# A change to a kernel

A Trainium2 kernel in Tile. Each change is traced through the code before it is run; then its result is given, and at the end why.

## The inputs

From the reference program:

~~~python
D_MODEL = 1024
BATCH = 1
SEQ = 512
DEPTH = 2
CHUNK = 64
Q_BLOCK = 128
ATT_HEADS = 8
ATT_HEAD_DIM = 64
IDX_HEADS = 8
IDX_DIM = 64
TOPK_MAX = 256
ROPE_THETA = 500000.0
ROPE_FRACTION_DIV = 4
GLA_HEADS = 4
GLA_DK = 128
GLA_DV = 256
GLA_GATE_RANK = 16
GLA_TAU = 16.0
D_FF = 2816
CONV_WIDTH = 3
LN_EPS = 1e-5
DN_ALPHA = (2.0 * DEPTH) ** 0.25
DN_BETA = (8.0 * DEPTH) ** -0.25
ATT_WIDTH = ATT_HEADS * ATT_HEAD_DIM
IDXQ_WIDTH = IDX_HEADS * IDX_DIM
GLA_K_WIDTH = GLA_HEADS * GLA_DK
GLA_V_WIDTH = GLA_HEADS * GLA_DV
IN_SPLITS = (ATT_WIDTH, ATT_WIDTH, ATT_WIDTH,
             IDXQ_WIDTH, IDX_DIM, IDX_HEADS,
             GLA_K_WIDTH, GLA_K_WIDTH, GLA_V_WIDTH, GLA_GATE_RANK, GLA_V_WIDTH,
             D_MODEL, D_MODEL)
IN_WIDTH = sum(IN_SPLITS)
kernel_name = "hybrid_dsa_gla_convffn_deepnorm"
F32 = jnp.float32
_drawn_inputs = setup_inputs
def setup_inputs(seed: int = 0) -> dict:
    key = jax.random.key(seed)
    ks = jax.random.split(key, 20)
    L, D = DEPTH, D_MODEL
    nrm = lambda k, shape, s: jax.random.normal(k, shape, F32) * s
    x = jax.random.normal(ks[0], (BATCH, SEQ, D), F32)
    offs = jax.random.randint(ks[1], (BATCH, 1), 0, 64) * CHUNK
    positions = (offs + jnp.arange(SEQ, dtype=jnp.int32)[None, :]).astype(jnp.int32)
    return {
        "x": x,
        "positions": positions,
        "w_in": nrm(ks[2], (L, D, IN_WIDTH), D ** -0.5),
        "gla_w_gate": nrm(ks[3], (L, GLA_GATE_RANK, GLA_K_WIDTH), GLA_GATE_RANK ** -0.5),
        "gla_b_gate": nrm(ks[4], (L, GLA_K_WIDTH), 0.1) + 1.0,
        "gla_norm_g": 1.0 + nrm(ks[5], (L, GLA_V_WIDTH), 0.02),
        "p_attn": nrm(ks[6], (L, ATT_WIDTH, D), ATT_WIDTH ** -0.5),
        "p_gla": nrm(ks[7], (L, GLA_V_WIDTH, D), GLA_V_WIDTH ** -0.5),
        "w_mix_out": nrm(ks[8], (L, D, D), DN_BETA * D ** -0.5),
        "b_mix_out": nrm(ks[9], (L, D), 0.02),
        "ln1_g": 1.0 + nrm(ks[10], (L, D), 0.02),
        "ln1_b": nrm(ks[11], (L, D), 0.02),
        "w_up": nrm(ks[12], (L, D, 2 * D_FF), D ** -0.5),
        "conv_w": nrm(ks[13], (L, CONV_WIDTH, 2 * D_FF), CONV_WIDTH ** -0.5),
        "conv_b": nrm(ks[14], (L, 2 * D_FF), 0.02),
        "w_down": nrm(ks[15], (L, D_FF, D), DN_BETA * D_FF ** -0.5),
        "ln2_g": 1.0 + nrm(ks[16], (L, D), 0.02),
        "ln2_b": nrm(ks[17], (L, D), 0.02),
    }
def setup_inputs(seed=0):
    import zlib
    import numpy as np
    out = dict(_drawn_inputs(seed))
    spreads = {}
    factors = {'gla_w_gate': 3.309, 'gla_b_gate': 6.229, 'gla_norm_g': 8.0, 'conv_b': 5.879}
    for name, (base, spread) in spreads.items():
        noise = np.random.default_rng([zlib.crc32(name.encode()), seed]).standard_normal(out[name].shape)
        drawn = base * np.exp(spread * noise) if base else spread * noise
        out[name] = __import__('jax').numpy.asarray(drawn.astype(out[name].dtype))
    for name, factor in factors.items():
        out[name] = (out[name] * factor).astype(out[name].dtype)
    return out
~~~

## The kernel

This version passes the check below. Parts that the changes do not touch are left out, as marked.

~~~python
import math
from contextlib import ExitStack
import numpy as np
import concourse.bass as bass
import concourse.bacc as bacc
import concourse.tile as tile
from concourse import mybir
from concourse.masks import make_identity
F32 = mybir.dt.float32
F32R = mybir.dt.float32r
I32 = mybir.dt.int32
AF = mybir.ActivationFunctionType
ALU = mybir.AluOpType
PSUM = bass.MemoryType.PSUM
DRAM = bass.MemoryType.DRAM
D, S, L = 1024, 512, 2
KT = D // 128
TB = S // 128
HEADS, HD = 8, 64
GH, DK, DV = 4, 128, 256
RANK = 16
FF = 2816
NF = FF // 128
TOPK = 128
EPS = 1e-5
ALPHA = (2.0 * L) ** 0.25
IK0 = 32
NSM = IK0 + 64 + 8
THETA = 500000.0
NEG = -1e30
OUT_OF_REACH = -1e38
TAKEN = -3e38
ROPED = ("iq", "aq", "ak")
TM_CHUNKS = ["iq", "gk", "gv0", "gv1", "aq", "ak", "av"]
COL = {"aq": 0, "ak": 512, "av": 1024, "iq": 1536, "ik": 2048, "iw": 2112, "gq": 2120, "gk": 2632,
       "gv0": 3144, "gv1": 3656, "glr": 4168, "gr": 4184, "ga": 5208, "gb": 6232}
FM = {"gq": 0, "gr": 4, "ga": 12, "gb": 20, "pgla": 28, "up": 36}
NFM = 36 + 2 * NF
KA = 14
def two_pi_parts():
    parts, rest = [], 2 * math.pi
    for _ in range(3):
        m, e = math.frexp(rest)
        c = math.floor(m * 4096) / 4096 * 2.0 ** e
        parts.append(c)
        rest -= c
    parts.append(float(np.float32(rest)))
    return parts
class Trunk:
    def __init__(self, ctx, tc, a, out):
        self.tc, self.nc, self.a, self.out = tc, tc.nc, a, out
        pool = lambda n, b, **k: ctx.enter_context(tc.tile_pool(name=n, bufs=b, **k))
# ... lines 53 to 68 left out
    def name(self, p):
        self.uid += 1
        return f"{p}{self.uid}"
    def u(self, dt=F32R, shape=(128, 2, 512)):
        return self.big.tile(list(shape), dt, name=self.name("u"), tag="u")
    def h(self, tag="h", bufs=None):
        return self.half.tile([128, 512], F32, name=self.name(tag), tag=tag, bufs=bufs)
    def small(self, shape, dt=F32, tag="s", bufs=None):
        return self.tiny.tile(list(shape), dt, name=self.name(tag), tag=tag, bufs=bufs)
    def mid(self):
        return self.lay.tile([128, 2, 256], F32R, name=self.name("mid"), tag="mid", bufs=3)
    def bank(self, pool):
        return pool.tile([128, 512], F32, name=self.name("ps"), tag="ps")
    def spawn(self, gen, rate=1):
        t = [gen, rate, False]
        self.tasks.append(t)
        return t
    def step(self, t):
        try:
            next(t[0])
        except StopIteration:
            t[2] = True
            self.tasks.remove(t)
    def tick(self):
        for t in list(self.tasks):
            for _ in range(t[1]):
                if not t[2]:
                    self.step(t)
    def finish(self, *ts):
        while any(not t[2] for t in ts):
            for t in ts:
                if not t[2]:
                    self.step(t)
    def plan(self, key, src, n=1024):
        self.seq.append((key, src, n))
    def pump(self, ahead, parts=None):
        while self.nsp < len(self.seq) and len(self.ready) < ahead:
            key, src, n = self.seq[self.nsp]
            self.nsp += 1
            raw = self.wraw.tile([128, n], F32, name=self.name("raw"), tag="raw")
            self.nc.sync.dma_start(raw.rearrange(src[1], **src[2]) if src[1] else raw, src[0])
            w = self.wsp.tile([128, 2, n], F32R, name=self.name("w"), tag="w")
            with self.tc.high_priority():
                for c in parts or (slice(0, n),):
                    self.split(w[:, 0, c], w[:, 1, c], raw[:, c])
            self.ready.append((key, w))
    def weight(self, key, keep=0):
        self.pump(4 + keep)
        k, w = self.ready.pop(0)
        assert k == key, (k, key)
        return w
    def split(self, hi, lo, src):
        first = self.nc.scalar.copy(hi, src)
        self.nc.vector.tensor_sub(lo, src, hi.bitcast(F32))
        return first
    def mm3(self, out, lh, ll, rh, rl, start, stop, high_first=False):
        mm = self.nc.tensor.matmul
        if high_first:
            mm(out, lh, rh, start=start, stop=False)
            mm(out, ll, rh, start=False, stop=False)
            mm(out, lh, rl, start=False, stop=stop)
            return
        mm(out, lh, rl, start=start, stop=False)
        mm(out, ll, rh, start=False, stop=False)
        mm(out, lh, rh, start=False, stop=stop)
    def fm_tile(self, w, tok=(0, S), ps=None):
        if ps is None:
            ps = self.bank(self.acc)
        t0, t1 = tok
        for k in range(KT):
            self.mm3(ps[:, t0:t1], w[:, 0, k * 128:(k + 1) * 128], w[:, 1, k * 128:(k + 1) * 128],
                     self.xT[:, k, 0, t0:t1], self.xT[:, k, 1, t0:t1], k == 0, k == KT - 1)
            if k % 2:
                self.tick()
        return ps
    def tm_chunk(self, l, chunk, evac, k_outer=False):
        ps = [self.bank(self.acc) for _ in range(TB)]
        for g in range(4):
            w = self.weight((l, chunk, g)).rearrange("p z (k n) -> p z k n", k=2)
            def mm(tb, kk):
                k, c = 2 * g + kk, slice(tb * 128, (tb + 1) * 128)
                self.mm3(ps[tb], self.xT[:, k, 0, c], self.xT[:, k, 1, c], w[:, 0, kk], w[:, 1, kk],
                         k == 0, k == KT - 1, k_outer and not g)
            if k_outer:
                for tb in range(TB):
                    mm(tb, 0)
            for tb in range(TB):
# ... lines 156 to 158 left out
                if g == 3:
                    with self.tc.high_priority():
                        evac(tb, ps[tb])
    def fm_chunk(self, l, chunk, evac, t0=0):
        ps = [self.bank(self.acc) for _ in range(4)]
        for g in range(4):
            w = self.weight((l, chunk, g)).rearrange("p z (k n) -> p z k n", k=2)
            for m in range(4):
                c = slice(m * 128, (m + 1) * 128)
                for kk in range(2):
                    k = 2 * g + kk
                    self.mm3(ps[m][:, t0:], w[:, 0, kk, c], w[:, 1, kk, c], self.xT[:, k, 0, t0:],
                             self.xT[:, k, 1, t0:], k == 0, k == KT - 1)
                self.tick()
                if g == 3:
                    with self.tc.high_priority():
                        evac(m, ps[m])
    def after(self, prev, fn, *a, **k):
        if prev is None:
            return fn(*a, **k)
        with self.tc.issue_after(getattr(prev, "ins", prev)):
            return fn(*a, **k)
    def constants(self):
        nc = self.nc
        c = self.cst
        self.ident = c.tile([128, 128], F32, name="ident")
        make_identity(nc, self.ident)
        trif = self.h()
        nc.gpsimd.memset(trif[:, :128], 1.0 / 16)
        nc.gpsimd.affine_select(trif[:, :128], trif[:, :128], pattern=[[-1, 128]], base=-1, channel_multiplier=1,
                                compare_op=ALU.is_ge, fill=0.0)
        nc.gpsimd.memset(trif[64:128, 0:64], 0.0)
        nc.gpsimd.memset(trif[:, 128:262], 0.0)
        nc.gpsimd.memset(trif[0:64, 134:135], 1.0 / 16)
        nc.gpsimd.memset(trif[64:128, 135:136], 1.0 / 16)
        self.tri = c.tile([128, 128], F32R, name="tri")
        nc.vector.tensor_copy(self.tri, trif[:, :128])
        self.ends = c.tile([128, 134], F32R, name="ends")
        nc.vector.tensor_copy(self.ends, trif[:, 128:262])
        self.nhalf = c.tile([128, 16], F32, name="nhalf")
        nc.gpsimd.memset(self.nhalf, -0.5)
        self.bias0 = c.tile([128, 128], F32, name="bias0")
        nc.gpsimd.memset(self.bias0, 0.0)
        nc.gpsimd.memset(self.bias0[0:64, 64:128], NEG)
    def rope_tables(self, prev):
        nc, c = self.nc, self.cst
        v = nc.vector
        pi_ = c.tile([128, TB], I32, name="posi")
        self.after(prev, nc.scalar.dma_start, pi_, self.a["positions"])
        pf = self.small([128, TB, 1], tag="pf", bufs=1)
        v.tensor_copy(pf[:, :, 0], pi_)
        inv = self.small([128, 8], tag="inv", bufs=1)
        for i in range(8):
            v.memset(inv[:, i:i + 1], float(np.float32(THETA ** (-i * 2.0 / 16))))
        sh = [128, TB, 8]
        ang, n, kh, kl, r = (self.h()[:, :TB * 8].rearrange("p (t i) -> p t i", t=TB) for _ in range(5))
        v.tensor_tensor(ang, pf.to_broadcast(sh), inv.unsqueeze(1).to_broadcast(sh), ALU.mult)
        magic = 1.5 * 2.0 ** 23
        v.tensor_scalar(n, ang, 1.0 / (2 * math.pi), magic, op0=ALU.mult, op1=ALU.add)
        v.tensor_scalar(n, n, magic, None, op0=ALU.subtract)
        v.tensor_scalar(kh, n, magic * 512, None, op0=ALU.add)
        v.tensor_scalar(kh, kh, magic * 512, None, op0=ALU.subtract)
        v.tensor_sub(kl, n, kh)
        src = ang
        for p in two_pi_parts():
            v.scalar_tensor_tensor(r, kh, -p, src, op0=ALU.mult, op1=ALU.add)
            v.scalar_tensor_tensor(r, kl, -p, r, op0=ALU.mult, op1=ALU.add)
            src = r
        lim = 3.14159250259
        v.tensor_scalar(r, r, lim, -lim, op0=ALU.min, op1=ALU.max)
        self.cos2 = c.tile([128, TB, 1, 16], F32, name="cos2")
        self.sin2 = c.tile([128, TB, 1, 16], F32, name="sin2")
        nc.scalar.activation(self.sin2[:, :, 0, 8:16], r, AF.Sin)
        nc.scalar.activation(kh, r, AF.Sin, scale=0.5)
        v.tensor_scalar(self.sin2[:, :, 0, 0:8], self.sin2[:, :, 0, 8:16], -1.0, None, op0=ALU.mult)
        v.tensor_mul(kl, kh, kh)
        for j in range(2):
            v.tensor_scalar(self.cos2[:, :, 0, j * 8:j * 8 + 8], kl, -2.0, 1.0, op0=ALU.mult, op1=ALU.add)
    def table_task(self):
        nc = self.nc
        self.ropeT = self.cst.tile([128, 2, S], F32, name="ropeT")
        sh = [128, TB, 8, 8]
        for _ in range(8):
            yield
        for z, parts in enumerate(((self.cos2, 0, 1), (self.sin2, 1, 0))):
            t = self.h()
            tv = t.rearrange("p (t r h) -> p t r h", t=TB, h=HEADS)
            for j in range(2):
                src = parts[0][:, :, 0, 8 * parts[1 + j]:8 * parts[1 + j] + 8]
                nc.vector.tensor_copy(tv[:, :, 8 * j:8 * j + 8], src.unsqueeze(3).to_broadcast(sh))
            yield
            ps = self.bank(self.tps)
            for tb in range(TB):
                nc.tensor.transpose(ps[:, tb * 128:(tb + 1) * 128], t[:, tb * 128:(tb + 1) * 128], self.ident)
            nc.scalar.copy(self.ropeT[:, z], ps)
            yield
    def rope(self, x, tb, heads):
        v = self.nc.vector
        sh = [128, heads, 16]
        cs, sn = self.cos2[:, tb].to_broadcast(sh), self.sin2[:, tb]
        p = self.small([128, heads, 16], tag="ra", bufs=1)
        q = self.small([128, heads, 16], tag="rb", bufs=1)
        v.tensor_mul(p, x[:, :, 0:16], cs)
        half = [128, heads, 8]
        v.tensor_mul(q[:, :, 0:8], x[:, :, 8:16], sn[:, :, 0:8].to_broadcast(half))
        v.tensor_mul(q[:, :, 8:16], x[:, :, 0:8], sn[:, :, 8:16].to_broadcast(half))
        v.tensor_add(x[:, :, 0:16], p, q)
    def layer_consts(self, l, prev=None):
        nc, a = self.nc, self.a
        raw = self.h()
        nc.gpsimd.memset(raw[:96], 0.0)
        for r in (0, 32, 64):
            prev = self.after(prev, nc.scalar.dma_start, raw[r:r + RANK + 1, :], a["w_gate"][l])
        self.wgate_raw = raw
        self.normg = self.lay.tile([128, 8], F32, name=self.name("ng"), tag="ng")
        prev = self.after(prev, nc.scalar.dma_start, self.normg, a["norm_g"][l])
        self.convw = self.lay.tile([128, 2 * NF, 3], F32, name=self.name("cw"), tag="cw")
        prev = self.after(prev, nc.scalar.dma_start, self.convw, a["conv_w"][l])
        self.convb = self.lay.tile([128, 2 * NF], F32, name=self.name("cb"), tag="cb")
        prev = self.after(prev, nc.scalar.dma_start, self.convb, a["conv_b"][l])
    def row(self, name, l):
        t = self.u(F32, (128, 1024))
        self.nc.scalar.dma_start(t, self.a[name][l:l + 1, :].to_broadcast([128, 1024]))
        return t
    def rstd_steps(self, var, n, wait=0):
        v = self.nc.vector
        ve, r, t = (self.small([128, 16], tag="rs")[:, :n] for _ in range(3))
        v.tensor_scalar(ve, var, EPS, None, op0=ALU.add)
        self.nc.gpsimd.tensor_tensor(r, ve, self.nhalf[:, :n], ALU.pow)
        for _ in range(wait):
            yield
        v.tensor_mul(t, r, r)
        v.tensor_mul(t, t, ve)
        v.tensor_scalar(t, t, -0.5, 1.5, op0=ALU.mult, op1=ALU.add)
        v.tensor_mul(r, r, t)
        return r
    def rstd(self, var, n):
        try:
            next(self.rstd_steps(var, n))
        except StopIteration as e:
            return e.value
    def plan_all(self, l):
        a = self.a
        P = self.plan
        fm = lambda m: P((l, "fm", m), (a["w_fm"][l, m], None))
        small = lambda: P((l, "small"), (a["w_small"][l], None), KT * NSM)
        for c in self.order[l]:
            if c == "small":
                small()
            elif c.startswith("gq"):
                fm(FM["gq"] + int(c[2:]))
            else:
                for g in range(4):
                    P((l, c, g), (a["w_tm"][l, TM_CHUNKS.index(c), g], None))
# ... lines 313 to 341 left out
    def do_small(self, l, pool):
        nc = self.nc
        w = self.weight((l, "small")).rearrange("p z (k m) -> p z k m", k=KT)
        ps = self.bank(pool)
        for k in range(KT):
            self.mm3(ps[:NSM], w[:, 0, k], w[:, 1, k], self.xT[:, k, 0], self.xT[:, k, 1], k == 0, k == KT - 1)
        self.sm = self.h()
        nc.scalar.copy(self.sm[:NSM], ps[:NSM])
        gl = self.gl
        nc.scalar.copy(gl[:RANK], ps[:RANK])
        nc.scalar.copy(gl[64:64 + RANK], ps[:RANK])
        nc.vector.tensor_sub(gl[32:32 + RANK], ps[:RANK], gl[:RANK].bitcast(F32))
        raw = self.wgate_raw
        self.wgate = self.h("r", 2).bitcast(F32R)
        nc.scalar.copy(self.wgate[:96], raw[:96])
        nc.vector.tensor_sub(self.wgate[64:96], raw[64:96], self.wgate[64:96].bitcast(F32))
    def decay_task(self):
        nc = self.nc
        self.dec = self.lay.tile([128, GH, 8], F32, name=self.name("dec"), tag="dec")
        ab, mn = [self.u(F32) for _ in range(2)], [self.u(F32) for _ in range(2)]
        last = None
        act = nc.scalar.activation
        for i in range(2):
            for j in range(2):
                tb = 2 * i + j
                z = self.bank(self.sps)
                nc.tensor.matmul(z, self.gl[:96, tb * 128:(tb + 1) * 128], self.wgate[:96],
                                 start=True, stop=True)
                act(ab[i][:, j], z, AF.Abs)
                nc.vector.tensor_scalar(mn[i][:, j], z, 0.0, None, op0=ALU.min)
                yield
            last = self.after(last, act, ab[i], ab[i], AF.Exp, scale=-1.0)
        tot = self.bank(self.tps)
        self.expE = [self.u(F32) for _ in range(2)]
        def parts(tb):
            lt = self.u()
            self.split(lt[:, 0], lt[:, 1], mn[tb // 2][:, tb % 2])
            return lt
        last = self.after(last, act, ab[0], ab[0], AF.Ln, bias=1.0)
        nc.vector.tensor_sub(mn[0][:, 0], mn[0][:, 0], ab[0][:, 0])
        ahead = parts(0)
        nc.vector.tensor_sub(mn[0][:, 1], mn[0][:, 1], ab[0][:, 1])
        last = self.after(last, act, ab[1], ab[1], AF.Ln, bias=1.0)
        nc.vector.tensor_sub(mn[1], mn[1], ab[1])
        for _ in range(9):
            yield
        for tb in range(TB):
            lt = ahead
            if tb < TB - 1:
                ahead = parts(tb + 1)
            e = self.bank(self.sps)
            for z in (1, 0):
                nc.tensor.matmul(e, self.tri, lt[:, z], start=z == 1, stop=z == 0)
            for z in (1, 0):
                nc.tensor.matmul(tot, self.ends[:, 6 - 2 * tb:134 - 2 * tb], lt[:, z], start=tb == 0 and z == 1,
                                 stop=tb == TB - 1 and z == 0)
            last = self.after(last, act, self.expE[tb // 2][:, tb % 2], e, AF.Exp)
            yield
            yield
        t = self.h()
        nc.scalar.copy(t[:32], tot[:32])
        ps = self.bank(self.tps)
        for h in range(GH):
            nc.tensor.transpose(ps[:, h * 32:(h + 1) * 32], t[:32, h * DK:(h + 1) * DK], self.ident[:32, :32])
        act(self.dec, ps[:, :GH * 32].rearrange("p (h c) -> p h c", h=GH)[:, :, :8], AF.Exp)
        yield
    def ik_task(self):
        nc = self.nc
        yield
        ps = self.bank(self.tps)
        for tb in range(TB):
            nc.tensor.transpose(ps[:, tb * 128:tb * 128 + NSM], self.sm[:NSM, tb * 128:(tb + 1) * 128],
                                self.ident[:NSM, :NSM])
        t = self.h()
        tv = t.rearrange("p (t f) -> p t f", t=TB)
        nc.scalar.copy(tv[:, :, 0:NSM - IK0], ps.rearrange("p (t f) -> p t f", t=TB)[:, :, IK0:NSM])
        self.iw = self.small([128, TB, HEADS], tag="iw", bufs=1)
        nc.vector.tensor_scalar(self.iw, tv[:, :, 64:64 + HEADS], HEADS ** -0.5, None, op0=ALU.mult)
        yield
        for tb in range(TB):
            self.rope(tv[:, tb, 0:64].unsqueeze(1), tb, 1)
        nc.vector.tensor_copy(tv[:, :, 64:128], tv[:, :, 0:64])
        yield
        ps = self.bank(self.tps)
        for tb in range(TB):
            nc.tensor.transpose(ps[:, tb * 128:(tb + 1) * 128], tv[:, tb], self.ident)
        self.ikT = self.u()
        self.split(self.ikT[:, 0], self.ikT[:, 1], ps)
        yield
    def staged(self, dr, late=False, cut=0):
        nc = self.nc
        v = nc.vector
        rows = dr.rearrange("(z m p) n -> m p z n", z=2, m=4)
        held = []
        def write(m, src):
            t = self.u()
            self.split(t[:, 0, cut:], t[:, 1, cut:], src[:, cut:])
            nc.gpsimd.dma_start(rows[m][:, :, cut:], t[:, :, cut:].bitcast(F32))
        def turn(src):
            self.finish(self.tables)
            x, y = self.h(), self.h()
            c = slice(cut, S)
            v.tensor_mul(x[:, c], src[:, c], self.ropeT[:, 0, c])
            v.tensor_mul(y[:64, c], src[64:, c], self.ropeT[64:, 1, c])
            v.tensor_mul(y[64:, c], src[:64, c], self.ropeT[:64, 1, c])
            v.tensor_add(x[:, c], x[:, c], y[:, c])
            return x
        def later(raw):
            x = turn(raw)
            yield
            write(0, x)
            yield
        def evac(m, ps):
            if m == 0 and late:
                raw = self.h()
                nc.scalar.copy(raw, ps)
                self.rotation = later(raw)
            elif m == 0:
                held.append(turn(ps))
            else:
                write(m, ps)
                if m == 1 and held:
                    write(0, held[0])
        return evac
    def load_task(self, dr, dst, low=None, cut=0):
        rows = dr.rearrange("(q h) n -> q h n", h=HEADS)
        load = self.nc.gpsimd.dma_start
        if low is not None:
            yield from self.rotation
        for _ in range(4):
            yield
        for hp in range(4):
            src = rows[:, 2 * hp:2 * hp + 2]
            t = self.u()
            if low is None:
                load(t[:, :, cut:].bitcast(F32), src[:, :, cut:])
            else:
                lo = self.u()
                for j in range(2):
                    load(t[64 * j:64 * j + 64].bitcast(F32), src[:64])
                    load(lo[64 * j:64 * j + 64].bitcast(F32), src[64:])
                low.append(lo)
            yield
            yield
            dst.append(t)
        for _ in range(2):
            yield
    def headwise(self, ps):
        t = self.u(F32R, (128, HEADS, 2, 64))
        self.split(t[:, :, 0], t[:, :, 1], ps.rearrange("p (h d) -> p h d", h=HEADS))
        return t.rearrange("p h z d -> p h (z d)")
    def mm2(self, out, q, k, kl):
        mm = self.nc.tensor.matmul
        mm(out, q, k, start=True, stop=False)
        mm(out, q, kl, start=False, stop=True)
    def index_task(self, iqT, deps):
        for d in deps:
            while not d[2]:
                yield
        nc = self.nc
        score = {}
        for qb in range(TB - 1, 0, -1):
            n = 128 * (qb + 1)
            sc = self.lay.tile([128, n], F32, name=self.name("sc"), tag=f"sc{qb}")
            score[qb] = sc
            q = slice(qb * 128, (qb + 1) * 128)
            for h in range(HEADS):
                ps = self.bank(self.sps)
                self.mm2(ps[:, :n], iqT[h // 2][:, h % 2, q], self.ikT[:, 0, :n], self.ikT[:, 1, :n])
                t = self.h("r", 2)
                nc.scalar.activation(t[:, :n], ps[:, :n], AF.Relu, scale=HD ** -0.5)
                w = self.iw[:, qb, h:h + 1]
                if h == 0:
                    nc.vector.tensor_scalar(sc, t[:, :n], w, None, op0=ALU.mult)
                else:
                    nc.vector.scalar_tensor_tensor(sc, t[:, :n], w, sc, op0=ALU.mult, op1=ALU.add)
                yield
            nc.vector.memset(sc[0:64, n - 64:n], OUT_OF_REACH)
        self.bias = {0: self.bias0}
        for qb in range(TB - 1, 0, -1):
            sc = score[qb]
            for r in range(TOPK // 8):
                m8 = self.small([128, 8], tag="m8")
                nc.vector.max(m8, sc)
                nc.vector.match_replace(sc, m8, sc, TAKEN)
                yield
            nc.vector.tensor_scalar(sc, sc, -2e38, NEG, op0=ALU.is_gt, op1=ALU.mult)
            self.bias[qb] = sc
            yield
    def scan_task(self, h0):
        while h0 and 0 not in self.read_done:
            yield
        nc = self.nc
        hs = (h0, h0 + 1)
        on = [self.u(F32, (128, 2, 2, DV)) for _ in range(2)]
        mv = self.small([128, TB, 2, 2], tag="mv")
        states = [self.h().rearrange("p (h v) -> p h v", h=2) for _ in range(2)]
        halves = (slice(0, 64), slice(64, 128))
        def update(tb):
            kd, gv = self.kd[tb], self.gv[h0 // 2][tb]
            kv = [self.bank(self.tps).rearrange("p (h v) -> p h v", h=2) for _ in halves]
            for i, h in enumerate(hs):
                kc, col = slice(h * DK, (h + 1) * DK), slice(i * DV, (i + 1) * DV)
                for n, (x, y) in enumerate(((0, 1), (1, 0), (0, 0))):
                    for p, o in zip(halves, kv):
                        nc.tensor.matmul(o[:, i], kd[p, x, kc], gv[p, y, col], start=n == 0, stop=n == 2)
            ss = []
            for j, o in enumerate(kv):
                c = 2 * tb + j
                with self.tc.high_priority():
                    t = self.u(F32R, (128, 2, 2, DV))
                    if c == 0:
                        self.split(t[:, 0], t[:, 1], o)
                        nc.vector.tensor_copy(states[1], o)
                    else:
                        old, state = states[c % 2], states[1 - c % 2]
                        for i, h in enumerate(hs):
                            nc.vector.scalar_tensor_tensor(state[:, i], old[:, i], self.dec[:, h, c:c + 1], o[:, i],
                                                           op0=ALU.mult, op1=ALU.add)
                        self.split(t[:, 0], t[:, 1], state)
                    ss.append(t)
            return ss
        def read(tb, j, ss):
            q, p = slice(tb * 128, (tb + 1) * 128), halves[j]
            o = self.bank(self.sps).rearrange("p (h v) -> p h v", h=2)
            for i, h in enumerate(hs):
                gq = self.gq[h]
                self.mm3(o[:, i], gq[:, 0, q], gq[:, 1, q], ss[:, 0, i], ss[:, 1, i], True, True)
            nc.scalar.copy(on[tb // 2][p, tb % 2], o[p])
            if j:
                for i in range(2):
                    bs = self.small([128, 6], tag="bs")
                    nc.vector.bn_stats(bs, on[tb // 2][:, tb % 2, i])
                    nc.vector.bn_aggr(mv[:, tb, i], bs)
        for tb in range(TB):
            ss = update(tb)
            for j in range(2):
                for _ in range(3 - j):
                    yield
                read(tb, j, ss[j])
            yield
        self.read_done.add(h0)
        yield
        r = yield from self.rstd_steps(mv[:, :, :, 1].rearrange("p t h -> p (t h)"), 2 * TB, 2)
        shift = self.small([128, 2 * TB], tag="sh", bufs=2)
        nc.vector.scalar_tensor_tensor(shift, mv[:, :, :, 0].rearrange("p t h -> p (t h)"), -1.0, r, op0=ALU.mult,
                                       op1=ALU.mult)
        yield
        for tb in range(TB):
            for i in range(2):
                x, j = on[tb // 2][:, tb % 2, i], 2 * tb + i
                nc.scalar.activation(x, x, AF.Identity, scale=r[:, j:j + 1], bias=shift[:, j:j + 1])
                yield
        for i, h in enumerate(hs):
            self.on[h] = [on[tb // 2][:, tb % 2, i] for tb in range(TB)]
    def softmax_steps(self, h, qT, kT, out):
        nc = self.nc
        hp = h // 2
        wide, slim = self.u(F32, (128, 1024)), self.h()
        at = {0: slim[:, 256:384], 1: slim[:, :256], 2: wide[:, 512:896], 3: wide[:, :512]}
        for qb in range(TB):
            n = 128 * (qb + 1)
            q = slice(qb * 128, (qb + 1) * 128)
            ps = self.bank(self.sps)
            k = kT[hp][:, h % 2, :n]
            nc.tensor.matmul(ps[:, :n], qT[hp][:, h % 2, q], k, start=True, stop=False)
            nc.tensor.matmul(ps[:, :n], self.ql[hp][:, h % 2, q], k, start=False, stop=True)
            lg = at[qb]
            mx = self.small([128, 4], tag="mx")
            nc.vector.tensor_tensor_reduce(out=lg, in0=ps[:, :n], in1=self.bias[qb], scale=1.0, scalar=TAKEN,
                                           op0=ALU.add, op1=ALU.max, accum_out=mx[:, 0:1])
            nc.vector.tensor_scalar(mx[:, 1:2], mx[:, 0:1], -(HD ** -0.5), None, op0=ALU.mult)
            nc.scalar.activation(lg, lg, AF.Exp, bias=mx[:, 1:2], scale=HD ** -0.5, accum_out=mx[:, 2:3])
            nc.vector.reciprocal(mx[:, 3:4], mx[:, 2:3])
            nc.vector.tensor_scalar(lg, lg, mx[:, 3:4], None, op0=ALU.mult)
            out.append(lg)
            yield
    def values_steps(self, h, P, V):
        nc = self.nc
        hp, p = h // 2, slice(64 * (h % 2), 64 * (h % 2) + 64)
        if h % 2 == 0:
            self.attnT[hp] = self.u()
        at = self.attnT[hp]
        PT = []
        for sb in range(TB):
            if sb == 0:
                pt = self.u()
            elif sb == 1:
                pt = self.lay.tile([128, 2, 384], F32R, name=self.name("pt"), tag="pt1")
            else:
                pt = self.mid()[:, :, :S - sb * 128]
            ps = self.bank(self.tps)
            for qb in range(sb, TB):
                nc.tensor.transpose(ps[:, qb * 128:(qb + 1) * 128], P[qb][:, sb * 128:(sb + 1) * 128], self.ident)
            self.split(pt[:, 0], pt[:, 1], ps[:, sb * 128:])
            PT.append(pt)
            yield
        ps = self.bank(self.sps)
        mm = nc.tensor.matmul
        for sb in range(TB):
            out, v, last = ps[:, sb * 128:], V[sb][:, h], sb == TB - 1
            if not sb:
                mm(out, v, PT[sb][:, 0], start=True, stop=False)
            mm(out[:64], v[:, :64], PT[sb][:, 1], start=False, stop=False)
            if sb:
                mm(out, v, PT[sb][:, 0], start=False, stop=last)
        low = self.h()
        nc.scalar.copy(low[:64], ps[64:])
        nc.vector.tensor_add(low[p], ps[:64], low[:64])
        self.split(at[p, 0], at[p, 1], low[p])
        yield
    def attention_task(self, qT, kT, V, deps):
        for d in deps:
            while not d[2]:
                yield
        prev = None
        for h in range(HEADS):
            while len(kT) <= h // 2:
                yield
            P = []
            yield from self.softmax_steps(h, qT, kT, P)
            if prev:
                yield from self.values_steps(h - 1, prev, V)
            prev = P
        yield from self.values_steps(HEADS - 1, prev, V)
    def gr_tile(self, l, k):
        if k % 2 == 0:
            self.gr.append(self.u(F32))
        self.nc.scalar.copy(self.gr[k // 2][:, k % 2], self.fm_tile(self.weight((l, "fm", FM["gr"] + k))))
    def gated_task(self):
        nc = self.nc
# ... lines 673 to 694 left out
        ya = self.bank(self.acc)
        w = self.wpa[:, :, m % 2]
        for k in range(4):
            self.mm3(ya, w[:, 0, k], w[:, 1, k], self.attnT[k][:, 0], self.attnT[k][:, 1], k == 0, k == 3)
        nc.vector.tensor_mul(sa, ya, sa)
        self.sa[m] = sa
    def merge_b(self, l, m):
        nc = self.nc
        yb = self.bank(self.acc)
        w = self.weight((l, "fm", FM["pgla"] + m))
        for k in range(KT):
            c = slice(k * 128, (k + 1) * 128)
            self.mm3(yb, w[:, 0, c], w[:, 1, c], self.oT[k][:, 0], self.oT[k][:, 1], k == 0, k == KT - 1)
        gb = self.fm_tile(self.weight((l, "fm", FM["gb"] + m)))
        sb = self.h()
        nc.scalar.activation(sb, gb, AF.Sigmoid)
        nc.vector.tensor_mul(sb, yb, sb)
        nc.vector.tensor_add(sb, self.sa[m], sb)
        mg = self.u()
        self.split(mg[:, 0], mg[:, 1], sb)
        self.merged.append(mg)
    MERGE = ["a0", "a1", "b0", "a2", "b1", "a3", "b2", "a4", "b3", "a5", "b4", "a6", "b5", "a7", "b6", "b7"]
    def norm_task(self, tb, g, b, wait):
        nc = self.nc
        x = self.x[tb]
        bs = self.small([128, 2, 6], tag="bs2")
        for j in range(2):
            nc.vector.bn_stats(bs[:, j], x[:, j * 512:(j + 1) * 512])
        mv = self.small([128, 2], tag="mv2")
        nc.vector.bn_aggr(mv, bs)
        r = self.rstd(mv[:, 1:2], 1)
        for j in range(2):
            c = slice(j * 512, (j + 1) * 512)
            nc.vector.scalar_tensor_tensor(x[:, c], x[:, c], mv[:, 0:1], g[:, c], op0=ALU.subtract, op1=ALU.mult)
            nc.vector.scalar_tensor_tensor(x[:, c], x[:, c], r, b[:, c], op0=ALU.mult, op1=ALU.add)
        for _ in range(wait):
            yield
        for j in range(2):
            ps = self.bank(self.tps)
            for k in range(4):
                nc.tensor.transpose(ps[:, k * 128:(k + 1) * 128], x[:, (4 * j + k) * 128:(4 * j + k + 1) * 128],
                                    self.ident)
            xt = self.xT[:, 4 * j:4 * j + 4, :, tb * 128:(tb + 1) * 128]
            self.split(xt[:, :, 0], xt[:, :, 1], ps.rearrange("p (k t) -> p k t", k=4))
            yield
    def norm_out(self, tb, g, b):
        nc = self.nc
        x = self.x[tb]
        cs = [slice(256 * j, 256 * j + 256) for j in range(4)]
        bs = self.small([128, 4, 6], tag="bs4", bufs=2)
        with self.tc.high_priority():
            for j, c in enumerate(cs):
                nc.vector.bn_stats(bs[:, j], x[:, c])
            mv = self.small([128, 2], tag="mv2")
            nc.vector.bn_aggr(mv, bs)
            ve, r, t = (self.small([128, 16], tag="rs")[:, :1] for _ in range(3))
            nc.vector.tensor_scalar(ve, mv[:, 1:2], EPS, None, op0=ALU.add)
            prev = nc.gpsimd.tensor_tensor(r, ve, self.nhalf[:, :1], ALU.pow)
        for c in (slice(0, 512), slice(512, 1024)):
            nc.vector.scalar_tensor_tensor(x[:, c], x[:, c], mv[:, 0:1], g[:, c], op0=ALU.subtract, op1=ALU.mult)
        nc.vector.tensor_mul(t, r, r)
        nc.vector.tensor_mul(t, t, ve)
        nc.vector.tensor_scalar(t, t, -0.5, 1.5, op0=ALU.mult, op1=ALU.add)
        nc.vector.tensor_mul(r, r, t)
        for j, c in enumerate(cs):
            nc.vector.scalar_tensor_tensor(x[:, c], x[:, c], r, b[:, c], op0=ALU.mult, op1=ALU.add)
            (nc.scalar if j % 2 else nc.sync).dma_start(self.out[tb * 128:(tb + 1) * 128, c], x[:, c])
        yield
    def mixer(self, l):
        nc = self.nc
        iqT, qT, kT, V = [], [], [], {}
        self.ql = []
        dr = {c: self.dram.tile([2 * 4 * 128, S], F32, name=f"{c}{l}") for c in ROPED}
        self.kd, self.gv, self.gq, self.on = {}, {0: {}, 1: {}}, {}, {}
        scans, self.read_done = [], set()
        self.gl = self.u(F32R, (128, 512))
        nc.gpsimd.memset(self.gl[:96].bitcast(F32), 1.0)
        nc.gpsimd.memset(self.gl[32:64].bitcast(F32), 0.0)
        idx = dct = ikt = None
        if l == 0:
            self.tables = self.spawn(self.table_task())
        else:
            self.gq_halves(l)
        self.attnT = {}
        for c in self.order[l]:
            if c == "small":
                self.do_small(l, self.sps)
                ikt = self.spawn(self.ik_task())
                dct = self.spawn(self.decay_task())
            elif c == "iq":
                self.fm_chunk(l, c, self.staged(dr[c], cut=128), 128)
                iqt = self.spawn(self.load_task(dr[c], iqT, cut=128))
                idx = self.spawn(self.index_task(iqT, [ikt, iqt]))
            elif c == "gk":
                def evac(tb, ps):
                    self.finish(dct)
                    t = self.expE[tb // 2][:, tb % 2]
                    nc.vector.tensor_mul(t, ps, t)
                    self.kd[tb] = self.u()
                    self.split(self.kd[tb][:, 0], self.kd[tb][:, 1], t)
                self.tm_chunk(l, c, evac)
            elif c.startswith("gq"):
                if l == 0:
                    h = int(c[2:])
                    self.keep_gq(h, self.fm_tile(self.weight((l, "fm", FM["gq"] + h))))
            elif c.startswith("gv") or c == "av":
                dst = V if c == "av" else self.gv[int(c[2])]
                def evac(tb, ps):
                    if c == "av":
                        dst[tb] = self.headwise(ps)
                    else:
                        dst[tb] = self.u()
                        self.split(dst[tb][:, 0], dst[tb][:, 1], ps)
                self.tm_chunk(l, c, evac, k_outer=c == self.order[0][0] and l == 0)
            else:
                self.fm_chunk(l, c, self.staged(dr[c], late=c == "aq"))
                self.spawn(self.load_task(dr[c], *((qT, self.ql) if c == "aq" else (kT,))))
            if c == ("gk", "gv0")[l] or c == "gv1":
                scans.append(self.spawn(self.scan_task(2 * len(scans))))
        self.finish(*scans)
        att = self.spawn(self.attention_task(qT, kT, V, [idx]), 2)
        self.gr, self.oT, self.sa, self.merged = [], [], {}, []
        for k in range(8):
            self.gr_tile(l, k)
        self.finish(att)
        gated = self.spawn(self.gated_task(), 2)
        for what, m in self.MERGE:
            if what + m == "a4":
                bo = self.row("b_mix_out", l)
            if what == "a":
                self.merge_a(l, int(m))
            else:
                self.finish(gated)
                self.merge_b(l, int(m))
        self.x = []
        for tb in range(TB):
            t = self.u(F32, (128, 1024))
            nc.scalar.dma_start(t, self.a["x"][tb * 128:(tb + 1) * 128, :] if l == 0 else self.xs[tb])
            self.x.append(t)
        g, b = self.row("ln1_g", l), self.row("ln1_b", l)
        for tb in range(TB):
            nc.vector.scalar_tensor_tensor(self.x[tb], self.x[tb], ALPHA, bo, op0=ALU.mult, op1=ALU.add)
        self.closing(l, "wout", self.merged, 0, KT, lambda tb: self.norm_task(tb, g, b, (5, 5, 6, 11)[tb]))
    def keep_gq(self, h, ps):
        t = self.u()
        self.nc.scalar.mul(t[:, 0], ps, DK ** -0.5)
        self.nc.vector.scalar_tensor_tensor(t[:, 1], ps, DK ** -0.5, t[:, 0].bitcast(F32), op0=ALU.mult,
                                            op1=ALU.subtract)
        self.gq[h] = t
    def gq_halves(self, l):
        ws, pss = [], [self.bank(self.acc) for _ in range(GH)]
        for tok in ((0, 256), (256, 512)):
            self.finish(*self.norms[tok[0] // 128:tok[1] // 128])
            for h in range(GH):
                if not tok[0]:
                    ws.append(self.weight((l, "fm", FM["gq"] + h)))
                self.fm_tile(ws[h], tok, pss[h])
                if tok[0]:
                    with self.tc.high_priority():
                        self.keep_gq(h, pss[h])
    def closing(self, l, key, src, k0, k1, norm):
        nc = self.nc
        def mm(ps, tb, k, w, f=slice(0, 512)):
            c = slice(tb * 128, (tb + 1) * 128)
            w = w.rearrange("p z (k n) -> p z k n", k=2)[:, :, :, f]
            for kk in range(2):
                self.mm3(ps[:, f], src[k + kk][:, 0, c], src[k + kk][:, 1, c], w[:, 0, kk], w[:, 1, kk], k + kk == k0,
                         k + kk == k1 - 1)
        def add(ps, tb, n):
            f = slice(n * 512, (n + 1) * 512)
            nc.vector.tensor_add(self.x[tb][:, f], ps, self.x[tb][:, f])
        self.norms = []
        ps = [self.bank(self.acc) for _ in range(TB)]
# ... lines 868 to 875 left out
        for tb in range(TB):
# ... lines 877 to 884 left out
            else:
                for k in range(k0, k1, 2):
                    if not tb:
                        ws[k] = self.weight((l, key, 1, k))
                    mm(ps, tb, k, ws[k])
# ... lines 890 to 893 left out
    def conv(self, m, ps):
        nc = self.nc
        c = self.h()
        w = self.convw
        nc.scalar.activation(c, ps, AF.Identity, scale=w[:, m, 2:3], bias=self.convb[:, m:m + 1])
        nc.vector.scalar_tensor_tensor(c[:, 1:], ps[:, :S - 1], w[:, m, 1:2], c[:, 1:], op0=ALU.mult, op1=ALU.add)
        nc.vector.scalar_tensor_tensor(c[:, 2:], ps[:, :S - 2], w[:, m, 0:1], c[:, 2:], op0=ALU.mult, op1=ALU.add)
        return c
# ... lines 902 to 914 left out
    def ffn(self, l):
# ... lines 916 to 919 left out
        for tok in ((0, 256), (256, 512)):
            self.finish(*self.norms[tok[0] // 128:tok[1] // 128])
            for m in range(4):
                if not tok[0]:
                    ws.append(self.weight((l, "fm", FM["up"] + m)))
                self.fm_tile(ws[m], tok, pss[m])
# ... lines 926 to 947 left out
        if l < L - 1:
            self.xs = {}
            for tb in range(TB):
                self.xs[tb] = self.dram.tile([128, D], F32, name=f"xs{tb}")
                nc.scalar.dma_start(self.xs[tb], self.x[tb])
    def run(self):
# ... lines 954 to 956 left out
        ps = self.bank(self.sps)
        for _ in range(8):
            nc.tensor.matmul(ps, warm[:, 0, :128], warm[:, 0], start=True, stop=True)
        nc.scalar.copy(warm[:, 1, :8], warm[:, 0, :8].bitcast(F32))
        for l in range(L):
            self.plan_all(l)
        self.xT = self.cst.tile([128, KT, 2, S], F32R, name="xT")
        raws = [self.u(F32) for _ in range(4)]
        with self.tc.high_priority():
            key, src, n = self.seq[0]
            self.nsp = 1
            raw = self.wraw.tile([128, n], F32, name=self.name("raw"), tag="raw")
            w = self.wsp.tile([128, 2, n], F32R, name=self.name("w"), tag="w")
            for k in range(2):
                c = slice(512 * k, 512 * k + 512)
                nc.sync.dma_start(raws[0][:, k], self.a["xT"][k])
                nc.sync.dma_start(raw[:, c], src[0][:, c])
                self.split(self.xT[:, k, 0], self.xT[:, k, 1], raws[0][:, k])
                self.split(w[:, 0, c], w[:, 1, c], raw[:, c])
            self.ready.append((key, w))
            for g in range(1, 4):
# ... lines 978 to 1012 left out
def kernel(**inputs):
    from concourse.bass_utils import run_bass_kernel_spmd as _run
    arrays = layout(inputs)
    nc = bacc.Bacc("TRN2", target_bir_lowering=False, num_devices=1)
    a = {k: nc.dram_tensor("in_" + k, v.shape, mybir.dt.from_np(v.dtype), kind="ExternalInput").ap()
         for k, v in arrays.items()}
    out = nc.dram_tensor("out_0", (S, D), F32, kind="ExternalOutput").ap()
    with tile.TileContext(nc) as tc, ExitStack() as ctx:
        Trunk(ctx, tc, a, out).run()
    r = _run(nc, [{"in_" + k: v for k, v in arrays.items()}], core_ids=[0])
    return r.results[0]["out_0"].reshape(1, S, D)
~~~

## The check

Each version is built for the chip and then run in the instruction-level simulator with its race detector on. The run must end, and the outputs must be finite and agree with the reference within bounds. A version can fail by a data race, a semaphore race, a deadlock, NaN or inf, wrong values, a read of memory that it has not written, or a refusal by the build. The simulator fills memory that was never written with NaN and refuses most reads of bytes that still belong to an earlier tile. Tile gives a tile its slot at its first write; tiles of one tag take their slots in the order in which the code first writes them, while other ready work may be reordered; a deadlock over slots is found when the kernel is built.

## Change 1, to the kernel above

~~~diff
--- before.py
+++ after.py
@@ -238,7 +238,7 @@
         nc = self.nc
         self.ropeT = self.cst.tile([128, 2, S], F32, name="ropeT")
         sh = [128, TB, 8, 8]
-        for _ in range(8):
+        for _ in range(14):
             yield
         for z, parts in enumerate(((self.cos2, 0, 1), (self.sin2, 1, 0))):
             t = self.h()
@@ -454,7 +454,7 @@
         def evac(m, ps):
             if m == 0 and late:
                 raw = self.h()
-                nc.scalar.copy(raw, ps)
+                nc.scalar.copy(raw[:, cut:], ps[:, cut:])
                 self.rotation = later(raw)
             elif m == 0:
                 held.append(turn(ps))
@@ -466,8 +466,9 @@
     def load_task(self, dr, dst, low=None, cut=0):
         rows = dr.rearrange("(q h) n -> q h n", h=HEADS)
         load = self.nc.gpsimd.dma_start
-        if low is not None:
-            yield from self.rotation
+        if self.rotation:
+            turning, self.rotation = self.rotation, None
+            yield from turning
         for _ in range(4):
             yield
         for hp in range(4):
@@ -582,11 +583,12 @@
             yield
         self.read_done.add(h0)
         yield
-        r = yield from self.rstd_steps(mv[:, :, :, 1].rearrange("p t h -> p (t h)"), 2 * TB, 2)
+        r = yield from self.rstd_steps(mv[:, :, :, 1].rearrange("p t h -> p (t h)"), 2 * TB, 5)
         shift = self.small([128, 2 * TB], tag="sh", bufs=2)
         nc.vector.scalar_tensor_tensor(shift, mv[:, :, :, 0].rearrange("p t h -> p (t h)"), -1.0, r, op0=ALU.mult,
                                        op1=ALU.mult)
-        yield
+        for _ in range(4):
+            yield
         for tb in range(TB):
             for i in range(2):
                 x, j = on[tb // 2][:, tb % 2, i], 2 * tb + i
@@ -763,7 +765,7 @@
     def mixer(self, l):
         nc = self.nc
         iqT, qT, kT, V = [], [], [], {}
-        self.ql = []
+        self.ql, self.rotation = [], None
         dr = {c: self.dram.tile([2 * 4 * 128, S], F32, name=f"{c}{l}") for c in ROPED}
         self.kd, self.gv, self.gq, self.on = {}, {0: {}, 1: {}}, {}, {}
         scans, self.read_done = [], set()
@@ -782,7 +784,7 @@
                 ikt = self.spawn(self.ik_task())
                 dct = self.spawn(self.decay_task())
             elif c == "iq":
-                self.fm_chunk(l, c, self.staged(dr[c], cut=128), 128)
+                self.fm_chunk(l, c, self.staged(dr[c], True, 128), 128)
                 iqt = self.spawn(self.load_task(dr[c], iqT, cut=128))
                 idx = self.spawn(self.index_task(iqT, [ikt, iqt]))
             elif c == "gk":
~~~

### Trace

1. The hunks in order.
   - `table_task`: 8 leading yields become 14. It touches `ropeT` (cst), two "h" tiles and tps banks.
   - `staged.evac`: the late copy is narrowed to `raw[:, cut:]`, an "h" tile fed from an acc bank.
   - `load_task`: the test on `low` becomes a test on `self.rotation`, which is then cleared.
   - `scan_task`: the `rstd_steps` wait goes from 2 to 5, and one yield becomes four. It touches tags "rs", "mv" and "sh".
   - `mixer`: `self.rotation = None` is set at the start of each layer.
   - `iq`: `staged(dr[c], True, 128)`, so the rotation of block 0 is late with cut 128.

2. Table delay. Could a reader meet `ropeT` before it exists? Its only printed reader is `turn`, which starts with `self.finish(self.tables)`. That loop steps the task until its flag is set, whether 8 or 14 yields remain. For iq, `turn` now runs inside `later`, inside `load_task`, inside `tick`. Stepping a generator that is already running would raise an error, but `table_task` calls neither `tick` nor `finish`, so it is suspended at that point. `tick` iterates over `list(self.tasks)` and tests `t[2]`, so a task removed by the nested `finish` is skipped. In layer 1 the flag is already true. Closed.

3. Narrowed copy, cut = 128. `raw[:, 128:512]` is written and `raw[:, 0:128]` never is. `turn` uses `c = slice(cut, S)` for every access: `src[:, c]`, `src[64:, c]`, `src[:64, c]`. `x` is written and read on `c`. For `y`, halves `[:64, c]` and `[64:, c]` are both written before the add. `write` splits `src[:, cut:]` and stores `t[:, :, cut:]`. For aq, cut is 0 and the slice is the whole tile. The PSUM source is also valid: `fm_chunk` with t0=128 runs matmuls into `ps[m][:, 128:]`, exactly the copied columns. No unwritten byte is read.

4. Engine legality of the new path. `raw` is fp32 SBUF written by ScalarE from PSUM. `v.tensor_mul(y[:64, c], src[64:, c], self.ropeT[64:, 1, c])` now has two SBUF inputs, both starting at partition 64. The other multiply has both at 0. The Trainium skill's Vector engine page ties its hang to two SBUF inputs starting in different quadrants; here the inputs match. The final add has x and y both at 0.

5. Who consumes which rotation? For iq, `self.rotation = later(raw)` is set in the evacuation at g=3, m=0, and the iq `load_task` is spawned when `fm_chunk` returns. Its body starts at the next tick, takes the generator and stores None. Could another task steal it during the ticks for m=1..3? A thief would be a `load_task` that has not begun, but any earlier one began during the 16 ticks of this `fm_chunk`. Could aq overwrite an unconsumed iq rotation? aq's assignment comes at g=3, after at least 13 ticks of its own chunk, and the first of those starts iq's task. ak's `load_task` finds None if aq came first, since ak's own ticks started aq's task. If ak came first, it found iq's generator already taken. The order list is not printed, but these arguments hold for any order in which chunks follow one another.

6. DRAM order for iq. `later` does `turn`, yields, does `write(0, x)`, yields and ends. Four more yields follow and then come the loads. Blocks 1 to 3 are written in `evac`, before the spawn. So all four row blocks of `dr`, for columns 128 to 511 of both z halves, are written in code ahead of `load(t[:, :, cut:]...)`. The DRAM tile dependency is then tracked. On the same gpsimd queue order alone would not suffice: the Trainium skill's DMA page requires a completion wait, which the framework generates from this recorded write-then-read. Columns 0 to 127 are neither stored nor loaded, and `index_task` uses qb 3, 2, 1, so q starts at 128.

7. Slots of tag "h". `raw` is held until `turn`, which takes x and y later. The pool size is left out, but `rope_tables` keeps ang, n, kh, kl and r together, so at least five slots exist. Among the tiles nearby (`sm`, the ik tile, the decay tile, scan `states`), which need a later "h" slot to be released? `sm` needs transposes into tps; the ik tile needs its own ops and transposes into tps; the states need "u", and `states[1]`, written first, also needs a slot for `states[0]`. `raw` waits on later "h" tiles and `states[1]` on `states[0]`; `sm`, the ik tile and the decay tile do not, so they drain and x and y likely get slots. The aq path already holds the same shape. The "u" tile for block 0 is transient; it moves later by a few ticks. The "u" count is not printed, so a cycle there can be neither formed nor shown.

8. Scan waits and the "mv" tag. Let scan 0 mark `read_done` at tick T, with scan 2 starting in the same tick. Scan 0 starts `rstd_steps` at T+1 and, after 5 yields, reads `mv` last at T+6 (formerly T+3). Scan 2 reads j=0 at T+3 and j=1 at T+5, where `bn_aggr` first writes its own `mv`. So two `mv` tiles now overlap by one tick. Is there a slot? `small` without `bufs` uses the pool default, and `rstd_steps` needs ve, r and t of tag "rs" alive at once under that default, so it is at least 3. Closed.

9. The "rs" and "sh" tags. Scan 0's `r` lives to about T+18. Scan 2 reaches its own `rstd_steps` after four passes of 3+2+1 = 24 yields, past T+24. They do not overlap. "sh" has 2 buffers. `self.on` is set at the end, and `self.finish(*scans)` precedes the attention and gated tasks.

10. Host-side progress. `attention_task` spins until `idx` is done, and `finish(att)` steps only `att`. `idx` must therefore finish through ticks beforehand. It needs 24 head steps and 3·17 = 51 selection steps, and `load_task` grows from 14 to 16 yields, about 91 in total. The eight `gr_tile` calls give 32 ticks and each later `fm_chunk` gives 16. With aq, ak and other chunks after iq the supply exceeds this, but the order is unprinted. The change adds only two ticks, so exhaustion is possible but not shown.

11. Weighing. The riskiest new access is the late read of iq block 0 through `raw`, closed by `c = slice(cut, S)` and by `yield from turning` ahead of the loads. What remains is unprinted pool sizes and tick margin, either of which would appear as a deadlock or hang. No fault follows from the printed lines, so the forecast is a pass.

Verdict before the run: it passes the check (chance of passing: 86 in 100).

### Result

The version passed the check. It also gave the right result on a Trainium2 chip.

## Why change 1 passed

A near version read memory that it had not written, or went out of bounds:

~~~text
RuntimeError: Attempt to read data for psum tensor ps49_405 (id: 8) accessed memory that's potentially conflicting with
  - ps28_230 (line 81, 
~~~

From that version to this one:

~~~diff
--- before.py
+++ after.py
@@ -455,5 +455,5 @@
             if m == 0 and late:
                 raw = self.h()
-                nc.scalar.copy(raw, ps)
+                nc.scalar.copy(raw[:, cut:], ps[:, cut:])
                 self.rotation = later(raw)
             elif m == 0:
~~~

The riskiest place is the new late rotation for iq. `self.fm_chunk(l, c, self.staged(dr[c], True, 128), 128)` passes t0 = 128, so the matmuls write only `ps[m][:, t0:]`, columns 128 to 511 of the 512-column bank. Columns 0 to 127 keep whatever the bank's previous tile left.

The line that keeps it right is `nc.scalar.copy(raw[:, cut:], ps[:, cut:])`: with cut = 128 it reads exactly the columns the matmuls wrote. Downstream, `turn` works on `c = slice(cut, S)` and `write` on `src[:, cut:]`, so the unwritten part of `raw` is never read.

The near version differs only in that line, `nc.scalar.copy(raw, ps)`. Its message reports a PSUM read of ps49_405 that conflicts with ps28_230, an older bank. The message as shown names no columns, but for aq cut is 0 and the two lines are the same, so the only bytes that the near version reads in addition are columns 0 to 127 of the iq bank. The deciding rule, refusal of a read of bytes still belonging to an earlier tile, comes from the stated check and the message.

In the earlier passing kernel the full copy ran only for aq, where `late=c == "aq"` went with t0 = 0 and a fully written bank.

The trace in hindsight. The forecast was right. Step 3 decided it: it matched `ps[m][:, 128:]` with the copied columns.

Step 7 is false in "keep ang, n, kh, kl and r together, so at least five slots": the last read of n is `v.tensor_sub(kl, n, kh)`, before the first write of r, so those lines show four live at once. Step 4 is false in "The other multiply has both at 0": two other multiplies exist, both starting at 0.

The recounts of steps 5, 8, 9 and 10 hold (13 and 16 ticks, T+6 against T+5, 24 yields, 24 + 51 + 16 = 91). Steps 5, 7 and 10 lacked the chunk order or pool sizes. The pass settles the slot and tick doubts of steps 7 and 10 for this build.

To carry over. When an evacuation path is reused for a chunk whose matmuls fill only part of a bank, check that every read of that bank starts at the same column as the matmul output, including a copy whose extra columns are never used later.
